# A change to a kernel

A Trainium2 kernel in raw Bass. Each change is traced through the code before it is run; then its result is given, and at the end why.

## The inputs

From the reference program:

~~~python
D_MODEL = 1024
BATCH = 1
SEQ = 1024
DEPTH = 1
DEC_BATCH = 8
DEC_SEQ = 1
PAST_LEN = 2048
PAGE_SIZE = 128
HEAD_DIM = 64
RET_WIDTH = D_MODEL // 2
RET_HEADS = RET_WIDTH // HEAD_DIM
NSA_WIDTH = D_MODEL - RET_WIDTH
NSA_HEADS = NSA_WIDTH // HEAD_DIM
NSA_KV_HEADS = 2
NSA_GROUP = NSA_HEADS // NSA_KV_HEADS
KV_WIDTH = NSA_KV_HEADS * HEAD_DIM
MIX_WIDTH = RET_WIDTH + NSA_WIDTH
N_BRANCH = 3
IN_SPLITS = (RET_WIDTH, RET_WIDTH, RET_WIDTH, RET_WIDTH, NSA_WIDTH,
             KV_WIDTH, KV_WIDTH, KV_WIDTH, KV_WIDTH, KV_WIDTH, KV_WIDTH,
             NSA_HEADS * N_BRANCH)
IN_WIDTH = 4 * RET_WIDTH + NSA_WIDTH + 6 * KV_WIDTH + NSA_HEADS * N_BRANCH
D_FF = 4 * D_MODEL
CMP_BLOCK = 64
CMP_HIDDEN = HEAD_DIM
N_SELECT = 16
WINDOW = 512
Q_BLOCK = 128
RET_CHUNK = 128
ROPE_BASE = 10000.0
EPS = 1e-6
NEG = -1e30
SCALE = HEAD_DIM ** -0.5
kernel_name = 'hymba_retnet_nsa_step'
~~~

The reference program's inputs, by name, type and shape:

~~~text
x_prompt: float32 [1, 1024, 1024]
x_sample: float32 [8, 1, 1024]
state_ret: float32 [1, 8, 8, 64, 64]
cache_cmp_k: float32 [1, 160, 128, 2, 64]
cache_cmp_v: float32 [1, 160, 128, 2, 64]
cache_sel_k: float32 [1, 160, 128, 2, 64]
cache_sel_v: float32 [1, 160, 128, 2, 64]
cache_win_k: float32 [1, 8, 512, 2, 64]
cache_win_v: float32 [1, 8, 512, 2, 64]
page_table: int32 [8, 16]
ln_pre_mix: float32 [1, 1024]
w_in: float32 [1, 1024, 3352]
ret_gn_w: float32 [1, 512]
cmp_pos_k: float32 [1, 64, 64]
cmp_w1_k: float32 [1, 64, 64, 64]
cmp_w2_k: float32 [1, 64, 64]
cmp_pos_v: float32 [1, 64, 64]
cmp_w1_v: float32 [1, 64, 64, 64]
cmp_w2_v: float32 [1, 64, 64]
w_o: float32 [1, 1024, 1024]
ln_post_mix: float32 [1, 1024]
ln_pre_ffn: float32 [1, 1024]
w_up: float32 [1, 1024, 4096]
w_down: float32 [1, 4096, 1024]
ln_post_ffn: float32 [1, 1024]
~~~

## The kernel

This version passes the check below. Parts that the changes do not touch are left out, as marked.

~~~python
import math
from contextlib import ExitStack
import numpy as np
import concourse.bass as bass
from concourse import mybir
ALU = mybir.AluOpType
ACT = mybir.ActivationFunctionType
AX = mybir.AxisListType
F32 = mybir.dt.float32
F32R = mybir.dt.float32r
BF16 = mybir.dt.bfloat16
I32 = mybir.dt.int32
P = 128
D_MODEL, SEQ, DEC = 1024, 1024, 8
HD = 64
RH, NH, G, R = 8, 8, 2, 4
# ... lines 17 to 23 left out
TOK = SEQ + DEC
TN = TOK // 3
KT = D_MODEL // P
NB = SEQ // P
NPG = PAST // PAGE
# ... lines 29 to 31 left out
ROWS = DEC * NH
CP = 40
_COLS = [("ident", P), ("center", P), ("ones", P), ("causal", P), ("winlow", P),
         ("cos", TOK), ("sin", TOK), ("inner", RH * P), ("qdec", 4 * P), ("kdec", RH), ("cdec", 4),
         ("gamma", 4), ("cmpbias", NB * CP), ("cmpvalid", NB * CP),
# ... lines 37 to 46 left out
def constants():
# ... lines 48 to 75 left out
    place = np.arange(CP)
# ... lines 77 to 79 left out
    put("cmpvalid", ok)
    row = np.arange(ROWS)
    own = row[:, None] // R == np.arange(DEC * G)[None, :]
# ... lines 83 to 85 left out
    put("earlier", np.broadcast_to(nu[None, None, :] < nu[None, :, None], (ROWS, NBLK, NBLK)))
    put("ownrow", row[:, None] // NH == np.arange(DEC)[None, :])
    put("headrows", row[:, None] // R == row[None, :] // R)
# ... lines 89 to 97 left out
class Stage(ExitStack):
# ... lines 99 to 102 left out
    def semaphore(self, name):
        self.taken.append(self.nc.alloc_semaphore(name=f"{self.tag}_{name}"))
# ... lines 105 to 108 left out
class Memory:
    def __init__(self, nc):
# ... lines 111 to 118 left out
        self.gate_tok = self.place("gate_tok", [P, NB + 1, 24], F32, o + 416)
# ... lines 120 to 123 left out
        self.ring = o
# ... lines 125 to 152 left out
        self.kcpT = self.place("cmp_kT_prompt", [P, G, CP], F32, lo + 2048)
        self.vcs = self.place("cmp_v_decoded", [P, 4, P], F32, lo + 2400 - 32)
        self.vcp = self.place("cmp_v_prompt", [CP, P], F32, lo + 4416)
# ... lines 156 to 160 left out
    def place(self, name, shape, dt, offset):
        return self.nc.alloc_sbuf_tensor_at(name, shape, dt, offset=offset)
    def const_at(self, name):
        return (int(self.const_base) + CO[name][0] * 4 + 31) // 32 * 32
    def c(self, name, rows=P):
        lo, hi = CO[name]
        return self.const[0:rows, lo:hi]
# ... lines 168 to 174 left out
class Stream:
    def __init__(self, ctx, m, ps, x_hi=None, x_lo=None):
        self.m, self.ps = m, ps
# ... lines 178 to 184 left out
    def load(self, sp, n, slot, src):
        sp.wait_ge(self.lo_ready, n + 1)
        sp.dma_start(self.m.wraw[slot][:], src).then_inc(self.raw_loaded[slot], 16)
# ... lines 188 to 191 left out
    def reduce_lo(self, dve, n, slot, half):
        dve.wait_ge(self.raw_loaded[slot], half * 16 + 16)
        dve.wait_ge(self.hi_ready, n + 1)
        dve.tensor_tensor(self.m.wlo[slot][:], self.m.wraw[slot][:], self.m.whi[slot][:].bitcast(F32),
                          ALU.subtract).then_inc(self.lo_ready, 1)
# ... lines 197 to 227 left out
def stage_prepare(nc, m, ps, io):
    with Stage(nc, "prep") as ctx:
# ... lines 230 to 234 left out
        rstd_ready, scaled, turned = s("rstd_ready"), s("scaled"), s("turned")
# ... lines 236 to 248 left out
        def _(sp):
# ... lines 250 to 256 left out
        def _(pool):
            pool.dma_start(xs[:], io["x_sample"][:, 0, :]).then_inc(xs_loaded, 16)
            for i, w in enumerate(("ln_pre_mix", "ln_post_mix", "ln_pre_ffn", "ln_post_ffn", "ret_gn_w")):
                src = io[w][0, :].rearrange("(k p) -> k p", p=P)
                pool.dma_start(lnrows[8 * i:8 * i + src.shape[0], :], src).then_inc(ln_loaded, 16)
# ... lines 262 to 267 left out
        def _(act):
            act.wait_ge(xs_loaded, 16)
            act.activation(junk[0:DEC, :], xs[:], ACT.Square, accum_out=sums[0:DEC, NB:NB + 1]).then_inc(squares, 1)
            for t in range(NB):
# ... lines 272 to 274 left out
                act.activation(junk[:], x[:, t, :], ACT.Square, accum_out=sums[:, t:t + 1]).then_inc(squares, 1)
# ... lines 276 to 289 left out
        def _(dve):
            for h in range(2):
                part = slice(4 * h, 4 * h + 4)
                dve.wait_ge(squares, 4 * h + 5)
                dve.tensor_scalar(rstd[:, part], sums[:, part], 1.0 / D_MODEL, EPS, ALU.mult, ALU.add).then_inc(mean_ready, 1)
                dve.wait_ge(root_ready, h + 1)
                dve.reciprocal(rstd[:, part], rstd[:, part]).then_inc(rstd_ready, 1)
                dve.wait_ge(rstd_ready, h + 1)
                for t in range(4 * h, 4 * h + 4):
                    dve.tensor_scalar(x[:, t, :], x[:, t, :], rstd[:, t:t + 1], None, ALU.mult).then_inc(scaled, 1)
            dve.tensor_scalar(rstd[0:DEC, NB:NB + 1], sums[0:DEC, NB:NB + 1], 1.0 / D_MODEL, EPS, ALU.mult,
                              ALU.add).then_inc(mean_ready, 1)
            dve.wait_ge(root_ready, 3)
            dve.reciprocal(rstd[0:DEC, NB:NB + 1], rstd[0:DEC, NB:NB + 1]).then_inc(rstd_ready, 1)
            dve.wait_ge(rstd_ready, 3)
            dve.tensor_scalar(xs[:], xs[:], rstd[0:DEC, NB:NB + 1], None, ALU.mult).then_inc(scaled, 1)
            for u, (kt, h) in enumerate(units):
                dve.wait_ge(hi_done, u + 1)
                cols = span(h)
                dve.scalar_tensor_tensor(m.lo[:, kt, cols], ps[:, u % 6, 0:cols.stop - cols.start],
                                         m.lnT[:, kt:kt + 1], m.hi[:, kt, cols].bitcast(F32),
                                         ALU.mult, ALU.subtract).then_inc(lo_done, 1)
# ... lines 312 to 315 left out
        def _(pe):
# ... lines 317 to 319 left out
            for u, (kt, h) in enumerate(units):
                if u >= 6:
                    pe.wait_ge(lo_done, u - 5)
                if h < 2:
                    pe.wait_ge(scaled, 4 * h + 4)
# ... lines 325 to 327 left out
                else:
                    pe.wait_ge(scaled, NB + 1)
# ... lines 330 to 332 left out
def stage_project(nc, m, ps, io):
    with Stage(nc, "proj") as ctx:
# ... lines 335 to 385 left out
        def _(sp):
# ... lines 387 to 389 left out
        def _(pe):
# ... lines 391 to 525 left out
        def _(act):
# ... lines 527 to 530 left out
            for turn, slot in slots:
# ... lines 532 to 565 left out
                elif slot == 11:
# ... lines 567 to 569 left out
                    for e, (part, wide) in enumerate(((rs[:, 0:2 * NB], vT[j % 2][:, 0:SEQ].rearrange("p (a f) -> p a f", f=HD)),
                                                      (rs[0:DEC, 2 * NB:], kv_dec[:, 0, :].rearrange("p (a f) -> p a f", f=HD)))):
                        act.wait_ge(rstd_ready, 2 * j + e + 1)
                        act.activation(wide, part.unsqueeze(2).broadcast_to(list(wide.shape)), ACT.Copy).then_inc(rstd_wide, 1)
# ... lines 574 to 583 left out
        def _(dve):
            def rope(j, x, t):
# ... lines 586 to 591 left out
                for a in range(4):
                    rows, to = slice(32 * a, 32 * a + 32), slice(32 * (a ^ 1), 32 * (a ^ 1) + 32)
                    dve.tensor_tensor(tmp[to], tile[rows], m.c("sin")[rows, chunk(t)], ALU.mult).then_inc(crossed, 1)
                dve.wait_ge(crossed, 4 * k + 4)
                dve.tensor_tensor(tile, tile, m.c("cos")[:, chunk(t)], ALU.mult).then_inc(roped, 1)
                dve.wait_ge(roped, 2 * k + 1)
                dve.tensor_tensor(tile, tile, tmp[:], ALU.add).then_inc(roped, 1)
            def decay_q(j):
# ... lines 600 to 602 left out
                dve.tensor_tensor(qd[:].rearrange("p (b n) -> p b n", n=P), qT[j % 2][:, 0:SEQ].rearrange("p (b n) -> p b n", n=P),
                                  m.c("qdec")[:, j * P:(j + 1) * P].unsqueeze(1).broadcast_to([P, NB, P]),
                                  ALU.mult).then_inc(q_decayed, 1)
            def make_diag(j):
                dve.wait_ge(dec_copied, j + 1)
                dve.tensor_tensor(v_diag[:], kv_dec[:, 1:2, :].broadcast_to([DEC, DEC, P]),
                                  m.c("ident")[0:DEC, 0:DEC].unsqueeze(2).broadcast_to([DEC, DEC, P]),
                                  ALU.mult).then_inc(diag_made, 1)
            def make_states(j):
                if j:
                    dve.wait_ge(state_stored, 64 * j)
                for i in range(NB):
# ... lines 615 to 619 left out
                    else:
                        dve.wait_ge(state_made, 8 * j + i)
                        dve.scalar_tensor_tensor(states[:, i, :], states[:, i - 1, :], m.c("cdec")[:, j:j + 1],
                                                 kv, ALU.mult, ALU.add).then_inc(state_made, 1)
            def make_dec_state(j):
                dve.wait_ge(state_loaded, 32 * j + 32)
                dve.wait_ge(outer_made, j + 1)
                dve.scalar_tensor_tensor(s_new[:], s_in[:], m.c("gamma")[:, j:j + 1],
                                         ps[:, 3, :].rearrange("p (b f) -> p b f", f=HD), ALU.mult, ALU.add).then_inc(dec_state, 1)
            def mask(j, pair):
# ... lines 630 to 632 left out
                dve.tensor_tensor(aT[pair % 2][:], ps[:, 3:5, 0:2 * P].rearrange("p a (b n) -> p a b n", n=P),
                                  m.c("inner")[:, j * 2 * P:(j + 1) * 2 * P].rearrange("p (a n) -> p a n", n=P).unsqueeze(2)
                                  .broadcast_to([P, 2, 2, P]), ALU.mult).then_inc(scores_masked, 1)
            def gate(j, t):
# ... lines 637 to 639 left out
                dve.scalar_tensor_tensor(m.mixT[:, j, chunk(t)], ps[:, 3 + t % 2, 0:TN], m.lnT[:, 32 + j:33 + j],
                                         m.mixT[:, 4 + j, chunk(t)], ALU.mult, ALU.mult).then_inc(gated, 1)
            def rstd(j):
                parts = ((rs[:, 0:2 * NB], ps[:, 6, 0:2 * NB]), (rs[0:DEC, 2 * NB:], ps[0:DEC, 6, 2 * NB:2 * NB + 2]))
                dve.wait_ge(var_made, j + 1)
                for part, var in parts:
                    dve.tensor_scalar(part, var, EPS, None, ALU.add).then_inc(var_in, 1)
                for e, (part, var) in enumerate(parts):
                    dve.wait_ge(root_done, 2 * j + e + 1)
                    dve.reciprocal(part, part).then_inc(rstd_ready, 1)
            def norm(j):
                dve.wait_ge(rstd_turned, j + 1)
                dve.wait_ge(gated, 3 * j + 3)
                for cols, bank in ((slice(SEQ, TOK), 5), (slice(0, 512), 3), (slice(512, SEQ), 4)):
                    tile = m.mixT[:, j, cols]
                    dve.tensor_tensor(tile, tile, ps[:, bank, 0:cols.stop - cols.start], ALU.mult).then_inc(normed, 1)
# ... lines 656 to 685 left out
            for c in range(7):
# ... lines 687 to 698 left out
                src = blocks(ps[:, 3:5, :])
                if c == 6:
                    dve.tensor_copy(m.gate_tok[:, 0:NB, :], src[:, :, P - 24:P]).then_inc(feat_copied, 1)
                    dve.tensor_copy(m.gate_tok[0:DEC, NB, :], ps[0:DEC, 5, P - 24:P]).then_inc(feat_copied, 1)
                else:
                    if c == 4:
                        dve.wait_ge(sk_stored, 32)
                    dve.tensor_copy(toks[c][:, 0:NB, :], src).then_inc(feat_copied, 1)
                    dve.tensor_copy(toks[c][0:DEC, NB, :], ps[0:DEC, 5, 0:P]).then_inc(feat_copied, 1)
        @block.gpsimd
        def _(pool):
# ... lines 710 to 739 left out
def load_pages(nc, eng, table, first, count, cache, slab_page, sem):
    for i in range(0, count, 4):
        _, pages = nc.values_load_multi_w_load_instructions(
# ... lines 743 to 746 left out
def stage_cache(nc, m, ps, io):
    with Stage(nc, "cache") as ctx:
# ... lines 749 to 768 left out
        A, W = m.A, m.M + 4 * TOK * 4
        slabs = [m.place("slab0_pages", [P, 73, P], F32, A), m.place("slab1_pages", [P, 64, P], F32, A + 73 * 512)]
        slab = [a[:].rearrange("p q (g d) -> p (q g) d", g=G) for a in slabs]
        w1 = [m.place("w1_k", [P, HD, HD], F32, m.ring), m.place("w1_v", [P, HD, HD], F32, W)]
        o = m.ring + 16384
# ... lines 774 to 779 left out
        bias = m.small[:, 32:34]
# ... lines 781 to 783 left out
        pc = m.place("dec_p_cmp", [ROWS, 4 * P], F32, A + 68128)
        dc = m.place("dec_const", [ROWS, DW], F32, m.ring)
        qz = m.place("dec_q_by_batch", [P, DEC, ROWS], F32, m.ring + 6432)
        o_row = m.place("dec_out_row", [ROWS, P], F32, m.ring + 6432)
# ... lines 788 to 801 left out
        assert o + 2528 <= m.ring + 24576
# ... lines 803 to 806 left out
        SECOND_BANK = (4, 7)
# ... lines 808 to 837 left out
        def wait_loaded(eng, loaded, at, times):
            for who, (_, count) in SHARES.items():
# ... lines 840 to 842 left out
        def _(sp):
# ... lines 844 to 852 left out
            sp.dma_start(scratch, m.gate_tok[0:DEC, NB, :]).then_inc(gates_out, 16)
# ... lines 854 to 869 left out
        def _(pool):
# ... lines 871 to 886 left out
        def _(pe):
            def first_product(n):
# ... lines 889 to 895 left out
                for who, (_, count) in ROUND_SHARES.items():
# ... lines 897 to 970 left out
            for i in range(24):
                src = pc[:, (i - 20) * P:(i - 19) * P] if i >= 20 else p[:, i * P + (i >= NPG):(i + 1) * P + (i >= NPG)]
                last = pe.transpose(ps[:, i // 8, (i % 8) * ROWS:(i % 8 + 1) * ROWS], src, m.c("ident")[0:ROWS, 0:ROWS])
# ... lines 974 to 994 left out
        def _(act):
# ... lines 996 to 999 left out
            for n, (kv, r) in enumerate(rounds):
# ... lines 1001 to 1017 left out
                for h in range(2):
                    src = ps[:, SECOND_BANK[h], :]
                    if kv == 0:
                        act.activation(m.kcsT[0:HD, (2 * r + h) * P:(2 * r + h + 1) * P], src[0:HD, 0:128], ACT.Copy, scale=0.5).then_inc(second_out, 1)
                        if r == 0:
                            for b in range(2):
                                act.activation(m.kcpT[b * HD:(b + 1) * HD, :, 32 * h:32 * h + NB],
                                               src[0:HD, 128:144].rearrange("p (n g) -> p g n", g=G), ACT.Copy, scale=0.5).then_inc(second_out, 1)
                    else:
                        for b in range(2):
                            act.activation(m.vcs[:, 2 * r + h, b * HD:(b + 1) * HD], src[:, 0:HD], ACT.Copy, scale=0.5).then_inc(second_out, 1)
                        if r == 0:
                            act.activation(m.vcp[32 * h:32 * h + NB, :], src[32 * h:32 * h + NB, HD:3 * HD], ACT.Copy, scale=0.5).then_inc(second_out, 1)
            act.wait_ge(cmp_dve, 3)
            act.activation(pc[:], pc[:], ACT.Exp, bias=col[:, 1:2], accum_out=col[:, 2:3]).then_inc(cmp_exp, 1)
# ... lines 1033 to 1044 left out
            act.activation(p[:, 0:PAST + 1], p[:, 0:PAST + 1], ACT.Exp, bias=col[:, 6:7], accum_out=col[:, 8:9]).then_inc(soft_exp, 1)
            act.wait_ge(soft_dve, 11)
            act.activation(p[:, PAST + 1:], p[:, PAST + 1:], ACT.Exp, bias=col[:, 7:8], accum_out=col[:, 9:10]).then_inc(soft_exp, 1)
# ... lines 1048 to 1058 left out
        def _(dve):
# ... lines 1060 to 1062 left out
            def gelu(n):
# ... lines 1064 to 1067 left out
                if r == 0:
                    dve.tensor_tensor(bias[:, kv:kv + 1], own[:, 144:145], other[:, 144:145], ALU.add).then_inc(bias_ready, 1)
                    dve.wait_ge(bias_ready, kv + 1)
                dve.scalar_tensor_tensor(xh[:, 0:w], own[:, 0:w], bias[:, kv:kv + 1], other[:, 0:w], ALU.add, ALU.add).then_inc(hidden_in, 1)
                dve.wait_ge(hidden_in, n + 1)
                dve.tensor_tensor(uh[:, 0:w], xh[:, 0:w], xh[:, 0:w], ALU.mult).then_inc(gelu_dve, 1)
                dve.wait_ge(gelu_dve, 4 * n + 1)
                dve.tensor_scalar(uh[:, 0:w], uh[:, 0:w], 0.044715, 1.0, ALU.mult, ALU.add).then_inc(gelu_dve, 1)
                dve.wait_ge(gelu_dve, 4 * n + 2)
                dve.tensor_tensor(uh[:, 0:w], uh[:, 0:w], xh[:, 0:w], ALU.mult).then_inc(gelu_dve, 1)
# ... lines 1078 to 1080 left out
                dve.scalar_tensor_tensor(hid[:, 0:w], uh[:, 0:w], 1.0, xh[:, 0:w], ALU.add, ALU.mult).then_inc(gelu_dve, 1)
            spread_w1(0)
            for h in range(NH):
                src = m.nqT[(h % 2) * HD:(h % 2 + 1) * HD, h // 2, SEQ:TOK]
                dve.tensor_copy(qc[:, :, h], src).then_inc(q_ready, 1)
# ... lines 1086 to 1093 left out
            for h in range(NH):
                g = h // R
                src = m.nqT[(h % 2) * HD:(h % 2 + 1) * HD, h // 2, SEQ:TOK]
                flat = qz[g * HD:(g + 1) * HD].rearrange("p b r -> p (b r)")
                dve.tensor_copy(flat[:, h:h + (ROWS + NH) * (DEC - 1) + 1:ROWS + NH], src).then_inc(q_ready, 1)
# ... lines 1099 to 1111 left out
            step.done(dve.tensor_tensor(pc[:], ps[0:ROWS, 7, :], take("ownblocks"), ALU.add))
            copy_k(5, 6)
            step.fence(dve)
            step.done(dve.tensor_reduce(col[:, 0:1], pc[:], AX.X, ALU.max))
            copy_k(6, 7)
            step.fence(dve)
            step.done(dve.tensor_scalar(col[:, 1:2], col[:, 0:1], -1.0, None, ALU.mult))
            copy_k(7, 9)
            dve.wait_ge(cmp_exp, 1)
            dve.reciprocal(col[:, 3:4], col[:, 2:3]).then_inc(soft_dve, 1)
            copy_k(9, 10)
            dve.wait_ge(soft_dve, 1)
            step.done(dve.tensor_scalar(pc[:], pc[:], col[:, 3:4], None, ALU.mult))
            copy_k(10, 11)
            step.fence(dve)
            step.done(dve.tensor_tensor(halves[:], pc[:, 0:256], pc[:, 256:512], ALU.add))
            copy_k(11, 12)
            step.fence(dve)
            step.done(dve.tensor_reduce(imp[:, 0, :].rearrange("p (h q) -> p h q", h=2),
                                        halves[:].rearrange("p (h b q g) -> p h q b g", h=2, b=4, g=G), AX.XY, ALU.add))
# ... lines 1132 to 1136 left out
            mine = imp[:, 1, :].unsqueeze(2).broadcast_to([ROWS, NBLK, NBLK])
            others = imp[:, 1, :].unsqueeze(1).broadcast_to([ROWS, NBLK, NBLK])
# ... lines 1139 to 1143 left out
            step.done(dve.tensor_tensor(eq[:], eq[:], take("earlier").rearrange("p (i j) -> p i j", j=NBLK), ALU.mult))
            copy_k(24, 25)
            step.fence(dve)
            step.done(dve.tensor_tensor(gt[:], gt[:], eq[:], ALU.add))
            copy_k(25, 26)
            step.fence(dve)
            step.done(dve.tensor_reduce(imp[:, 2, :], gt[:], AX.X, ALU.add))
            copy_k(26, 27)
            step.fence(dve)
            step.done(dve.tensor_scalar(imp[:, 3, :], imp[:, 2, :], NSEL - 0.5, NEG, ALU.is_gt, ALU.mult))
# ... lines 1154 to 1157 left out
            for c in (0, 2, 1, 3):
# ... lines 1159 to 1162 left out
                soft.done(dve.tensor_tensor(p[:, cols].rearrange("p (q h t) -> p q h t", q=4, h=2),
                                            scores.rearrange("p (q h t) -> p q h t", q=4, h=2),
                                            imp[:, 3, :].rearrange("p (h q) -> p q h", h=2)[:, 4 * c:4 * c + 4].unsqueeze(3)
                                            .broadcast_to([ROWS, 4, 2, CB]), ALU.add))
# ... lines 1167 to 1169 left out
            soft.done(dve.memset(p[:, PAST + 1:PAST + 2], NEG))
            soft.fence(dve)
            soft.done(dve.tensor_reduce(col[:, 4:5], p[:, 0:PAST + 1], AX.X, ALU.max))
            soft.fence(dve)
            soft.done(dve.tensor_scalar(col[:, 6:7], col[:, 4:5], -1.0, None, ALU.mult))
            soft.done(dve.tensor_reduce(col[:, 5:6], p[:, PAST + 1:], AX.X, ALU.max))
            soft.fence(dve)
            soft.done(dve.tensor_scalar(col[:, 7:8], col[:, 5:6], -1.0, None, ALU.mult))
            soft.done(dve.tensor_scalar(pc[:], pc[:], gates[:, 0:1], None, ALU.mult))
            for w, cols in enumerate((slice(0, PAST + 1), slice(PAST + 1, PAST + WIN + 2))):
                dve.wait_ge(soft_exp, w + 1)
                soft.done(dve.reciprocal(col[:, 10 + w:11 + w], col[:, 8 + w:9 + w]))
                soft.fence(dve)
                soft.done(dve.tensor_scalar(p[:, cols], p[:, cols], col[:, 10 + w:11 + w], gates[:, 1 + w:2 + w], ALU.mult, ALU.mult))
                soft.fence(dve)
                soft.done(dve.tensor_scalar(pn[:, w, :], take("ownrow"), p[:, cols.stop - 1:cols.stop], None, ALU.mult))
            for n, (k, hi, lo) in enumerate(((m.selkT, m.sel_hi, m.sel_lo), (m.winkT, m.win_hi, m.win_lo))):
                dve.wait_ge(keys_hi, n + 1)
                dve.tensor_tensor(lo[:, :, 0:SEQ], k[:, :, 0:SEQ], hi[:].bitcast(F32), ALU.subtract).then_inc(keys_lo, 1)
            out = Steps(out_dve)
            for i in range(2):
                dve.wait_ge(odd_out, i + 1)
                out.done(dve.tensor_tensor(o_sum[:, 4 * i:4 * i + 4, :], o_odd[:, 4 * i:4 * i + 4, :],
                                           ps[0:ROWS, 5 + i, :].rearrange("p (b f) -> p b f", f=P), ALU.add))
            out.fence(dve)
            out.done(dve.tensor_tensor(o_sum[:], o_sum[:], take("ownrow").unsqueeze(2).broadcast_to([ROWS, DEC, P]), ALU.mult))
            out.fence(dve)
            out.done(dve.tensor_reduce(o_row[:], o_sum[:].rearrange("p b f -> p f b"), AX.X, ALU.add))
            out.fence(dve)
            out.done(dve.tensor_tensor(o_row[:], o_row[:], ps[0:ROWS, 4, 0:P], ALU.add))
            dve.wait_ge(out_turned, 1)
            for h in range(NH):
                g = h // R
                dve.tensor_copy(m.mixT[(h % 2) * HD:(h % 2 + 1) * HD, 4 + h // 2, SEQ:TOK],
                                ps[g * HD:(g + 1) * HD, 3, h:ROWS:NH]).then_inc(placed, 1)
def stage_attend(nc, m, ps, io):
    with Stage(nc, "att") as ctx:
        s = ctx.semaphore
# ... lines 1208 to 1213 stand in the diff
        PW = SEQ + WIN + P + CP
# ... lines 1215 to 1220 stand in the diff
        sel_hi, win_hi, sel_lo, win_lo = m.sel_hi, m.win_hi, m.sel_lo, m.win_lo
        pT = [m.place(f"att_pT{i}", [P, 13, R, P], F32, m.A + 26624 * i) for i in range(2)]
        pcT = [m.place(f"att_p_cmpT{i}", [CP, R, P], F32, m.A + 53248 + 2048 * i) for i in range(2)]
        ORDER = [NB - 1 - n for n in range(NB)]
        steps = [(i, g, r) for i in ORDER for g in range(G) for r in range(R)]
        KW = WIN // P + 1
        def window(i):
            return max(0, i - KW + 1), i + 1
        groups, first_group = [], []
        for k, (i, g, r) in enumerate(steps):
            n = i + 1 + min(i + 1, KW)
            first_group.append(len(groups))
            groups += [(k, a, min(a + 4, n)) for a in range(0, n, 4)]
        first_group.append(len(groups))
        def block_cols(i, a):
            return slice(a * P, (a + 1) * P) if a <= i else slice(SEQ + (a - i - 1) * P, SEQ + (a - i) * P)
        block = ctx.enter_context(nc.Block())
        @block.sync
        def _(sp):
            sp.dma_start(m.w_first[:], io["w_o"][0].rearrange("(kt p) n -> p kt n", p=P)[:, :, 0:P]).then_inc(first_loaded, 16)
            sp.wait_ge(first_loaded, 16)
        @block.tensor
        def _(pe):
            def keys(bank, g, a, w, hi, lo, q):
                for n, k in enumerate((hi, lo)):
                    if w == P:
                        last = pe.matmul(ps[:, bank, 0:2 * P].rearrange("p (a n) -> p a n", n=P), q,
                                         k[:, g, a:a + P].unsqueeze(1).broadcast_to([P, 2, P]), start=(n == 0), stop=(n == 1))
                    else:
                        last = pe.matmul(ps[:, bank, 0:w], q, k[:, g, a:a + w], start=(n == 0), stop=(n == 1))
                return last
            def sel_keys(k):
                i, g, r = steps[k]
                h = g * R + r
                q = q_split[i % 2][:, h // 2, h % 2, :]
# ... lines 1256 to 1262 stand in the diff
                          skip_group_check=True).then_inc(sel_scores, 1)
            def group_blocks(i, g):
                for x in range(R):
                    h = g * R + x
                    pe.matmul(ps[:, 3, 256 + x * CP:256 + (x + 1) * CP], q_split[i % 2][:, h // 2, h % 2, :].bitcast(F32), m.kcpT[:, g, :],
                              start=(i < KW - 1 and x == 0), stop=True, skip_group_check=True)
                return pe.matmul(ps[:, 3, 256:256 + R * CP].rearrange("p (a n) -> p a n", n=CP), m.ident_bf[:],
                                 bias_bf[:, i, :].unsqueeze(1).broadcast_to([P, R, CP]), start=False, stop=True, skip_group_check=True)
            def other_keys(k):
                i, g, r = steps[k]
# ... lines 1273 to 1279 stand in the diff
                    if a == lo and i >= KW - 1:
                        pe.matmul(ps[:, 2, 0:P], m.ident_bf[:], m.winlow_bf[:], start=False, stop=True, skip_group_check=True)
                    if a + 4 >= hi:
# ... lines 1283 to 1294 stand in the diff
                        pe.wait_ge(copied, n - 1)
                    for x in range(a, b):
                        last = pe.transpose(ps[:, 4 + n % 2, (x - a) * P:(x - a + 1) * P], p[k % 3][:, block_cols(i, x)], m.c("ident"))
# ... lines 1298 to 1303 stand in the diff
                        last = pe.transpose(ps[0:CP, 6 + grp % 2, x * P:(x + 1) * P], pcm[grp % 2][:, x, :], m.c("ident"))
                    last.then_inc(cmp_turned, 1)
            def output(grp, part):
                i, g, _ = steps[grp * R]
                n = i + 1 + min(i + 1, KW)
                lo, _ = window(i)
                if part == 0:
                    pe.wait_ge(copied, first_group[(grp + 1) * R])
                    pe.wait_ge(cmp_copied, grp + 1)
                rows = slice(g * HD, (g + 1) * HD)
                out = [ps[e * HD:(e + 1) * HD, 6 + grp % 2, :] for e in range(2)]
                pairs = (n + 2) // 2
                first, end = 2 * (pairs * part // 4), min(2 * (pairs * (part + 1) // 4), n + 1)
                for y in range(first, end):
                    if y == 0:
                        last = pe.matmul(out[1], m.vcp[:, rows], pcT[grp % 2][:], start=True, stop=False)
                    else:
                        x = y - 1
                        v = m.sv_tok[:, x, rows] if x <= i else m.wv_tok[:, lo + x - i - 1, rows]
                        last = pe.matmul(out[x % 2], v, pT[grp % 2][:, x, :, :], start=(x == 0), stop=(x >= n - 2))
                if part == 3:
                    last.then_inc(out_made, 1)
            pe.wait_ge(casts, 1)
            for k in range(len(steps) + 6):
                if k < len(steps):
                    sel_keys(k)
                if 2 <= k < len(steps) + 2:
                    turn(k - 2)
                if k < len(steps):
                    other_keys(k)
                if k >= R + 2:
                    output((k - 2) // R - 1, (k - 2) % R)
        @block.scalar
        def _(act):
            def split_q(n):
                i = ORDER[n]
                for e in range(2):
                    rows = slice(e * HD, (e + 1) * HD)
                    act.activation(q_split[i % 2][rows, :, e, :], m.nqT[rows, :, i * P:(i + 1) * P], ACT.Copy).then_inc(q_hi, 1)
            split_q(0)
            for k in range(len(steps) + 2):
                if k % 8 == 2 and k // 8 + 1 < NB:
                    split_q(k // 8 + 1)
                if k >= 2:
                    t = k - 2
                    for n in range(first_group[t], first_group[t + 1]):
                        _, a, b = groups[n]
                        act.wait_ge(turned, n + 1)
                        if t % R == 0 and t // R >= 2:
                            act.wait_ge(out_made, t // R - 1)
                        act.activation(pT[(t // R) % 2][:, a:b, t % R, :],
                                       ps[:, 4 + n % 2, 0:(b - a) * P].rearrange("p (a n) -> p a n", n=P), ACT.Copy).then_inc(copied, 1)
                    if t % R == R - 1:
                        grp = t // R
                        act.wait_ge(cmp_turned, grp + 1)
                        act.activation(pcT[grp % 2][:], ps[0:CP, 6 + grp % 2, :].rearrange("p (a n) -> p a n", n=P), ACT.Copy).then_inc(cmp_copied, 1)
                if k < len(steps):
                    i, g, r = steps[k]
# ... lines 1362 to 1380 stand in the diff
                i = ORDER[n]
                for e in range(2):
                    rows, other = slice(e * HD, (e + 1) * HD), slice((1 - e) * HD, (2 - e) * HD)
# ... lines 1384 to 1389 stand in the diff
                if grp:
                    dve.wait_ge(out_copied, 2 * grp)
                dve.tensor_copy(half[:], ps[HD:P, 6 + grp % 2, :].rearrange("p (a n) -> p a n", n=P)).then_inc(half_out, 1)
                dve.wait_ge(half_out, grp + 1)
                for e in range(2):
                    dve.tensor_tensor(m.mixT[e * HD:(e + 1) * HD, 4 + 2 * g:6 + 2 * g, i * P:(i + 1) * P],
                                      ps[0:HD, 6 + grp % 2, :].rearrange("p (a e n) -> p e a n", e=2, n=P)[:, e],
                                      half[:].rearrange("p (a e) n -> p e a n", e=2)[:, e], ALU.add).then_inc(out_copied, 1)
            dve.tensor_copy(bias_bf[:], m.c("cmpbias").rearrange("p (a n) -> p a n", n=CP)).then_inc(casts, 1)
            split_q(0)
            for k in range(len(steps) + 2):
                if k < len(steps):
                    i, g, r = steps[k]
# ... lines 1403 to 1426 stand in the diff
                    i, g, r = steps[k]
# ... lines 1428 to 1434 stand in the diff
            add_halves(len(steps) // R - 1)
def tail_tiles():
    tiles = [("o", 0, n, (c,)) for c in range(3) for n in range(KT)]
    for q in range(QUARTERS):
        tiles += [("up", q, n, (0,)) for n in range(KT)] if q == 0 else []
        tiles += [("up", q, n, (0, 1, 2) if q else (1, 2)) for n in range(KT)]
        if q < QUARTERS - 1:
            tiles += [("down", q, n, (0, 1, 2)) for n in range(KT)]
        else:
            tiles += [("down", q, n, (c,)) for c in range(3) for n in range(KT)]
    units = [(p, c) for p, tile in enumerate(tiles) for c in tile[3]]
    return tiles, units
def stage_tail(nc, m, ps, io, h_rows):
    with Stage(nc, "tail") as ctx:
        s = ctx.semaphore
        raw_loaded = [s(f"raw_loaded{i}") for i in range(4)]
        hi_ready, lo_ready, unit_done, o_evacuated, evacuated = s("w_hi_ready"), s("w_lo_ready"), s("unit_done"), s("o_evacuated"), s("evacuated")
        mix_hi, mix_lo, squared, summed = s("mix_hi"), s("mix_lo"), s("squared"), s("summed")
        x_loaded, x_turned = [s(f"x_loaded{c}") for c in range(3)], s("x_turned")
        totals, mean, root, inverse, diagonal, spread = s("totals"), s("mean"), s("root"), s("inverse"), s("diagonal"), s("spread")
        normed, h_ready, n_hi, n_lo, h_squared, h_summed, h_copied = (
            s(n) for n in ("normed", "h_ready", "n_hi", "n_lo", "h_squared", "h_summed", "h_copied"))
        h_totals, h_mean, h_root, h_inverse, h_diagonal, h_spread, rstd_ready = (
            s(n) for n in ("h_totals", "h_mean", "h_root", "h_inverse", "h_diagonal", "h_spread", "rstd_ready"))
        h_stored, h_loaded = [s(f"h_stored{c}") for c in range(3)], [s(f"h_loaded{c}") for c in range(3)]
        f_squared, f_hi, f_lo = s("f_squared"), s("f_hi"), s("f_lo")
        y_squared, y_summed, y_normed, y_ready = s("y_squared"), s("y_summed"), s("y_normed"), s("y_ready")
        y_totals, y_mean, y_root, y_inverse, y_diagonal, y_spread = (
            s(n) for n in ("y_totals", "y_mean", "y_root", "y_inverse", "y_diagonal", "y_spread"))
        y_turned, y_copied, stored = s("y_turned"), s("y_copied"), s("stored")
        last_stored = s("last_stored")
        tiles, units = tail_tiles()
        NU = len(units)
        first_unit = [next(u for u, (p, c) in enumerate(units) if p == n) for n in range(len(tiles))]
        last_unit = [max(u for u, (p, c) in enumerate(units) if p == n) for n in range(len(tiles))]
        rounds_at = {last_unit[p - 2] + 1: p for p in range(2, len(tiles))}
        FIRST = 4
        raw_slot = [FIRST if p == 0 else p % 4 if p < 3 * KT else p % 2 for p in range(len(tiles))]
        raw_use = [raw_slot[:p + 1].count(raw_slot[p]) for p in range(len(tiles))]
# ... lines 1474 to 1526 left out
        def _(sp):
# ... lines 1528 to 1530 left out
            for p, (what, q, n, _) in enumerate(tiles):
# ... lines 1532 to 1537 left out
                if what == "o":
                    src = w_o[:, :, cols]
                elif what == "up":
                    src = w_up[:, :, q * D_MODEL + n * P:q * D_MODEL + (n + 1) * P]
                else:
                    src = w_down[:, q * KT:(q + 1) * KT, cols]
                sp.dma_start(wraw[raw_slot[p]][:], src).then_inc(raw_loaded[raw_slot[p]], 16)
# ... lines 1545 to 1554 left out
        def _(pool):
# ... lines 1556 to 1586 left out
        def _(pe):
# ... lines 1588 to 1595 left out
            def sum_h(grp):
                pe.wait_ge(h_squared, 4 * grp + 4)
                if grp % 2 == 0 and grp:
                    pe.wait_ge(h_copied, grp // 2)
                for i in range(4):
                    last = pe.matmul(ps[32 * i:32 * i + 32, 7, 0:TN], ones[:, 0:32], hsq[(4 * grp + i) % 5][:], start=(grp % 2 == 0),
                                     stop=(grp % 2 == 1), skip_group_check=True)
# ... lines 1603 to 1662 left out
            for u, (p, c) in enumerate(units):
# ... lines 1664 to 1669 left out
                what, q, n, _ = tiles[p]
# ... lines 1671 to 1696 left out
        def _(act):
# ... lines 1698 to 1706 left out
            def evacuate(u):
                p, c = units[u]
                what, q, n, _ = tiles[p]
# ... lines 1710 to 1792 left out
        def _(dve):
            def reduce_lo(p):
# ... lines 1795 to 1797 left out
                dve.tensor_tensor(m.wlo[p % 2][:], wraw[raw_slot[p]][:], m.whi[p % 2][:].bitcast(F32), ALU.subtract).then_inc(lo_ready, 1)
            def split(n):
                c, a = n // 4, n % 4
                dve.wait_ge(mix_hi, n + 1)
                dve.tensor_tensor(m.lo[:, 2 * a:2 * a + 2, chunk(c)], m.mixT[:, 2 * a:2 * a + 2, chunk(c)],
                                  m.hi[:, 2 * a:2 * a + 2, chunk(c)].bitcast(F32), ALU.subtract).then_inc(mix_lo, 1)
            def evacuate(u):
                p, c = units[u]
                what, q, n, _ = tiles[p]
                if what == "o":
# ... lines 1808 to 1810 left out
                    if n:
                        dve.tensor_tensor(acc[c % 2][:], acc[c % 2][:], msq[n % 2][:], ALU.add).then_inc(summed, 1)
                    return
                dve.wait_ge(unit_done, u + 1)
                if what == "up":
# ... lines 1816 to 1820 left out
                    dve.scalar_tensor_tensor(r[k % 3][:], ps[:, u % 3, 0:TN], 0.0, m.rstd_ffn[:, chunk(c)], ALU.max, ALU.mult).then_inc(evacuated, 1)
                elif q == 0:
                    dve.tensor_copy(y[:, n, chunk(c)], ps[:, u % 3, 0:TN]).then_inc(evacuated, 1)
                else:
                    dve.tensor_tensor(y[:, n, chunk(c)], y[:, n, chunk(c)], ps[:, u % 3, 0:TN], ALU.add).then_inc(evacuated, 1)
            def hidden_lo(u):
# ... lines 1827 to 1829 left out
                dve.tensor_tensor(flo[:, n, chunk(c)], f[k % 3][:], fhi[:, n, chunk(c)].bitcast(F32), ALU.subtract).then_inc(f_lo, 1)
            def add_y_square(u):
# ... lines 1832 to 1835 left out
                if n:
                    dve.tensor_tensor(y_acc[c % 2][:], y_acc[c % 2][:], ysq[n % 2][:], ALU.add).then_inc(y_summed, 1)
            def on_diagonal(d, n):
                return dve.tensor_tensor(d[:], m.c("ident", SUB)[:, 0:SUB].unsqueeze(1).broadcast_to([SUB, 4, SUB]),
                                         small(n).unsqueeze(2).broadcast_to([SUB, 4, SUB]), ALU.mult)
            def behind_chunk(k, j):
                if j == 1 and k < 3:
                    dve.wait_ge(totals, k + 1)
                    dve.tensor_scalar(small(0), ps[0:SUB, 6, 0:4], 1.0 / D_MODEL, EPS, ALU.mult, ALU.add).then_inc(mean, 1)
                    dve.wait_ge(root, k + 1)
                    dve.reciprocal(small(0), small(0)).then_inc(inverse, 1)
                    dve.wait_ge(inverse, k + 1)
                    on_diagonal(diag, 0).then_inc(diagonal, 1)
                if j == 2 and k:
                    dve.wait_ge(h_totals, k)
                    dve.tensor_scalar(small(1), ps[0:SUB, 6, 4:8], 1.0 / (32 * D_MODEL), EPS, ALU.mult, ALU.add).then_inc(h_mean, 1)
                    dve.wait_ge(h_root, k)
                    dve.reciprocal(small(1), small(1)).then_inc(h_inverse, 1)
                    dve.wait_ge(h_inverse, k)
                    on_diagonal(h_diag, 1).then_inc(h_diagonal, 1)
            def residual(c, kt):
# ... lines 1857 to 1860 left out
                dve.scalar_tensor_tensor(hT[:, kt, cols], hT[:, kt, cols], m.lnT[:, 8 + kt:9 + kt], ps[:, 5, 0:TN],
                                         ALU.mult, ALU.mult).then_inc(normed, 1)
                dve.wait_ge(normed, g + 1)
                dve.wait_ge(x_turned, g + 1)
                dve.tensor_tensor(hT[:, kt, cols], hT[:, kt, cols], ps[:, 3 + g % 2, 0:TN], ALU.add).then_inc(h_ready, 1)
            def normed_lo(c, kt):
                cols = chunk(c)
                dve.wait_ge(n_hi, KT * c + kt + 1)
                dve.scalar_tensor_tensor(m.lo[:, kt, cols], hT[:, kt, cols], m.lnT[:, 16 + kt:17 + kt], m.hi[:, kt, cols].bitcast(F32),
                                         ALU.mult, ALU.subtract).then_inc(n_lo, 1)
            def y_inverse_root(c):
                dve.wait_ge(y_totals, c + 1)
                dve.tensor_scalar(small(2), ps[0:SUB, 6, 8:12], 1.0 / D_MODEL, EPS, ALU.mult, ALU.add).then_inc(y_mean, 1)
                dve.wait_ge(y_root, c + 1)
                dve.reciprocal(small(2), small(2)).then_inc(y_inverse, 1)
                dve.wait_ge(y_inverse, c + 1)
                on_diagonal(y_diag, 2).then_inc(y_diagonal, 1)
            def finish_y(c, kts):
                cols = chunk(c)
                for kt in kts:
# ... lines 1881 to 1883 left out
                    dve.scalar_tensor_tensor(y[:, kt, cols], y[:, kt, cols], m.lnT[:, 24 + kt:25 + kt], ps[:, 5, 0:TN],
                                             ALU.mult, ALU.mult).then_inc(y_normed, 1)
                for kt in kts:
                    dve.wait_ge(y_normed, KT * c + kt + 1)
                    dve.tensor_tensor(y[:, kt, cols], y[:, kt, cols], m.h_again[:, kt, cols], ALU.add).then_inc(y_ready, 1)
# ... lines 1889 to 1928 left out
        ps = ctx.enter_context(nc.psum_tensor("psum", [P, 8, 512], F32))
# ... lines 1930 to 1946 left out
def kernel(**inputs):
# ... lines 1948 to 1953 left out
    for name in _INS:
        a = _np.ascontiguousarray(inputs[name])
        arrays[f"in_{name}"] = a
        io[name] = nc.dram_tensor(f"in_{name}", a.shape, _mybir.dt.from_np(a.dtype), kind="ExternalInput").ap()
    arrays["in_const"], arrays["in_dec_const"] = constants()
    io["const"] = nc.dram_tensor("in_const", (P, CW), F32, kind="ExternalInput").ap()
    io["dec_const"] = nc.dram_tensor("in_dec_const", (ROWS, DW), F32, kind="ExternalInput").ap()
    for name, shape in _OUTS:
        io[name] = nc.dram_tensor(f"out_{name}", shape, F32, kind="ExternalOutput").ap()
    build(nc, io)
    r = _run(nc, [arrays], core_ids=[0])
    return tuple(r.results[0][f"out_{name}"] for name, _ in _OUTS)
~~~

## The check

Each version is built for the chip and then run in the instruction-level simulator with its race detector on. The run must end, and the outputs must be finite and agree with the reference within bounds. A version can fail by a data race, a semaphore race, a deadlock, NaN or inf, wrong values, a read of memory that it has not written, or a refusal by the build. The simulator fills memory that was never written with NaN and refuses most reads of bytes that still belong to an earlier tile.

## Change 1, to the kernel above

~~~diff
--- before.py
+++ after.py
@@ -1208,6 +1208,8 @@
         casts, sel_scores, win_scores, maxima = s("casts"), s("sel_scores"), s("win_scores"), s("maxima")
         exps, coef, scaled = s("exps"), s("coef"), s("scaled")
         first_loaded = s("first_loaded")
+        blk_scores, blk_steps, blk_exps, blk_coef, blk_scaled = (
+            s("blk_scores"), s("blk_steps"), s("blk_exps"), s("blk_coef"), s("blk_scaled"))
         q_hi, q_lo, half_out = s("q_hi"), s("q_lo"), s("half_out")
         turned, copied = s("turned"), s("copied")
         cmp_turned, cmp_copied, out_made, out_copied = s("cmp_turned"), s("cmp_copied"), s("out_made"), s("out_copied")
@@ -1215,6 +1217,7 @@
         p = [m.place(f"att_p{i}", [P, PW], F32, m.ring + 6816 * i) for i in range(3)]
         pcm = [m.place(f"att_p_cmp{i}", [P, R, CP], F32, m.ring + 20448 + 640 * i) for i in range(2)]
         col = m.place("att_columns", [P, 3, 12], F32, m.ring + 21728)
+        blk = [m.place(f"att_block_columns{i}", [P, 4, R], F32, m.ring + 22528 + 64 * i) for i in range(2)]
         bias_bf = m.place("att_cmp_bias", [P, NB, CP], BF16, m.ring + 21888)
         q_split = [m.place(f"att_q_split{i}", [P, NH // 2, 2, P], F32R, m.A + 57344 + 4096 * i) for i in range(2)]
         half = m.place("att_out_half", [HD, 4, P], F32, m.A + 65536)
@@ -1256,7 +1259,7 @@
                 if g == 0 and r == 0:
                     pe.wait_ge(q_lo, 2 * ORDER.index(i) + 2)
                 if k:
-                    pe.wait_ge(exps, 3 * k - 2)
+                    pe.wait_ge(exps, 2 * k - 1)
                 for a in range(0, (i + 1) * P, 512):
                     keys(a // 512, g, a, min(512, (i + 1) * P - a), sel_hi, sel_lo, q)
                 pe.matmul(ps[:, i // 4, (i % 4) * P:(i % 4 + 1) * P], m.ident_bf[:], m.causal_bf[:], start=False, stop=True,
@@ -1273,7 +1276,7 @@
                 h = g * R + r
                 q = q_split[i % 2][:, h // 2, h % 2, :]
                 if k:
-                    pe.wait_ge(exps, 3 * k)
+                    pe.wait_ge(exps, 2 * k)
                 lo, hi = window(i)
                 for a in range(lo, hi, 4):
                     last = keys(2 + (a - lo) // 4, g, a * P, min(hi - a, 4) * P, win_hi, win_lo, q)
@@ -1283,12 +1286,14 @@
                         at = hi - 1 - lo
                         last = pe.matmul(ps[:, 2 + at // 4, (at % 4) * P:(at % 4 + 1) * P], m.ident_bf[:], m.causal_bf[:],
                                   start=False, stop=True, skip_group_check=True)
+                last.then_inc(win_scores, 1)
                 if r == 0:
-                    last = group_blocks(i, g)
-                last.then_inc(win_scores, 1)
+                    if k:
+                        pe.wait_ge(blk_steps, 4 * (k // R) - 2)
+                    group_blocks(i, g).then_inc(blk_scores, 1)
             def turn(k):
                 i, g, r = steps[k]
-                pe.wait_ge(scaled, 3 * (k + 1))
+                pe.wait_ge(scaled, 2 * (k + 1))
                 for n in range(first_group[k], first_group[k + 1]):
                     _, a, b = groups[n]
                     if n >= 2:
@@ -1298,6 +1303,7 @@
                     last.then_inc(turned, 1)
                 if r == R - 1:
                     grp = k // R
+                    pe.wait_ge(blk_scaled, grp + 1)
                     if grp >= 2:
                         pe.wait_ge(out_copied, 2 * (grp - 1))
                     for x in range(R):
@@ -1362,19 +1368,18 @@
                     grp = k // R
                     if k >= 3:
                         act.wait_ge(turned, first_group[k - 2])
-                    if k >= 2 * R and r == 0:
-                        act.wait_ge(cmp_turned, grp - 1)
                     c = col[:, k % 3, :]
-                    act.wait_ge(maxima, 3 * k + 1)
+                    act.wait_ge(maxima, 2 * k + 1)
                     w = (i + 1) * P
                     act.activation(p[k % 3][:, 0:w], ps[:, 0:2, :].rearrange("p a n -> p (a n)")[:, 0:w], ACT.Exp,
                                    bias=c[:, 1:2], accum_out=c[:, 4:5]).then_inc(exps, 1)
-                    act.wait_ge(maxima, 3 * k + 3)
+                    act.wait_ge(maxima, 2 * k + 2)
                     w = min(i + 1, KW) * P
                     act.activation(p[k % 3][:, SEQ:SEQ + w], ps[:, 2:4, :].rearrange("p a n -> p (a n)")[:, 0:w], ACT.Exp,
                                    bias=c[:, 2:3], accum_out=c[:, 5:6]).then_inc(exps, 1)
-                    act.activation(pcm[grp % 2][:, r, :], ps[:, 3, 256 + r * CP:256 + (r + 1) * CP], ACT.Exp, bias=c[:, 0:1],
-                                   accum_out=c[:, 3:4]).then_inc(exps, 1)
+                    if r == 0:
+                        act.wait_ge(blk_steps, 4 * grp + 2)
+                        act.activation(pcm[grp % 2][:], pcm[grp % 2][:], ACT.Exp).then_inc(blk_exps, 1)
         @block.vector
         def _(dve):
             def split_q(n):
@@ -1384,6 +1389,30 @@
                     dve.wait_ge(q_hi, 2 * n + e + 1)
                     dve.tensor_tensor(q_split[i % 2][other, :, e, :], m.nqT[rows, :, i * P:(i + 1) * P],
                                       q_split[i % 2][rows, :, e, :].bitcast(F32), ALU.subtract).then_inc(q_lo, 1)
+            def over_blocks(x):
+                return x.unsqueeze(2).broadcast_to([P, R, CP])
+            def shift_blocks(grp):
+                b, src = blk[grp % 2], ps[:, 3, 256:256 + R * CP].rearrange("p (a n) -> p a n", n=CP)
+                dve.wait_ge(blk_scores, grp + 1)
+                if grp >= 2:
+                    dve.wait_ge(blk_scaled, grp - 1)
+                    dve.wait_ge(cmp_turned, grp - 1)
+                dve.tensor_reduce(b[:, 0, :], src, AX.X, ALU.max).then_inc(blk_steps, 1)
+                dve.wait_ge(blk_steps, 4 * grp + 1)
+                dve.tensor_tensor(pcm[grp % 2][:], src, over_blocks(b[:, 0, :]), ALU.subtract).then_inc(blk_steps, 1)
+            def scale_blocks(grp):
+                i, g, _ = steps[grp * R]
+                b = blk[grp % 2]
+                dve.wait_ge(blk_exps, grp + 1)
+                dve.tensor_reduce(b[:, 1, :], pcm[grp % 2][:], AX.X, ALU.add).then_inc(blk_steps, 1)
+                dve.wait_ge(blk_steps, 4 * grp + 3)
+                dve.reciprocal(b[:, 2, :], b[:, 1, :]).then_inc(blk_steps, 1)
+                dve.wait_ge(blk_steps, 4 * grp + 4)
+                dve.scalar_tensor_tensor(b[:, 3, :], b[:, 2, :], m.c("cmpvalid")[:, i * CP:i * CP + 1],
+                                         m.gate_tok[:, i, 3 * g * R:3 * (g + 1) * R].rearrange("p (a n) -> p a n", n=3)[:, :, 0],
+                                         ALU.mult, ALU.mult).then_inc(blk_coef, 1)
+                dve.wait_ge(blk_coef, grp + 1)
+                dve.tensor_tensor(pcm[grp % 2][:], pcm[grp % 2][:], over_blocks(b[:, 3, :]), ALU.mult).then_inc(blk_scaled, 1)
             def add_halves(grp):
                 i, g, _ = steps[grp * R]
                 dve.wait_ge(out_made, grp + 1)
@@ -1403,24 +1432,24 @@
                     c = col[:, k % 3, :]
                     dve.wait_ge(sel_scores, k + 1)
                     if k >= 3:
-                        dve.wait_ge(scaled, 3 * (k - 2))
+                        dve.wait_ge(scaled, 2 * (k - 2))
                     dve.tensor_reduce(c[:, 1:2], ps[:, 0:2, :].rearrange("p a n -> p (a n)")[:, 0:(i + 1) * P], AX.X, ALU.max, negate=True).then_inc(maxima, 1)
                 if 1 <= k <= len(steps):
                     t = k - 1
                     i, g, r = steps[t]
                     h = g * R + r
                     c = col[:, t % 3, :]
-                    dve.wait_ge(exps, 3 * (t + 1))
-                    dve.reciprocal(c[:, 6:9], c[:, 3:6]).then_inc(coef, 1)
+                    dve.wait_ge(exps, 2 * (t + 1))
+                    dve.reciprocal(c[:, 7:9], c[:, 4:6]).then_inc(coef, 1)
                     dve.wait_ge(coef, 2 * t + 1)
-                    dve.tensor_tensor(c[:, 9:12], c[:, 6:9], m.gate_tok[:, i, 3 * h:3 * h + 3], ALU.mult).then_inc(coef, 1)
+                    dve.tensor_tensor(c[:, 10:12], c[:, 7:9], m.gate_tok[:, i, 3 * h + 1:3 * h + 3], ALU.mult).then_inc(coef, 1)
                     dve.wait_ge(coef, 2 * t + 2)
                     w = (i + 1) * P
                     dve.tensor_scalar(p[t % 3][:, 0:w], p[t % 3][:, 0:w], c[:, 10:11], None, ALU.mult).then_inc(scaled, 1)
                     w = min(i + 1, KW) * P
                     dve.tensor_scalar(p[t % 3][:, SEQ:SEQ + w], p[t % 3][:, SEQ:SEQ + w], c[:, 11:12], None, ALU.mult).then_inc(scaled, 1)
-                    pc = pcm[(t // R) % 2][:, r, :]
-                    dve.scalar_tensor_tensor(pc, pc, c[:, 9:10], m.c("cmpvalid")[:, i * CP:(i + 1) * CP], ALU.mult, ALU.mult).then_inc(scaled, 1)
+                    if r == 0:
+                        scale_blocks(t // R)
                 if k % 8 == 3 and k // 8 + 1 < NB:
                     split_q(k // 8 + 1)
                 if k < len(steps):
@@ -1428,7 +1457,8 @@
                     c = col[:, k % 3, :]
                     dve.wait_ge(win_scores, k + 1)
                     dve.tensor_reduce(c[:, 2:3], ps[:, 2:4, :].rearrange("p a n -> p (a n)")[:, 0:min(i + 1, KW) * P], AX.X, ALU.max, negate=True).then_inc(maxima, 1)
-                    dve.tensor_reduce(c[:, 0:1], ps[:, 3, 256 + r * CP:256 + (r + 1) * CP], AX.X, ALU.max, negate=True).then_inc(maxima, 1)
+                    if r == 0:
+                        shift_blocks(k // R)
                 if k % R == 2 and k >= 2 * R + 2:
                     add_halves(k // R - 2)
             add_halves(len(steps) // R - 2)
~~~

### Trace

1. The hunks in order.
 - Semaphores: adds `blk_scores`, `blk_steps`, `blk_exps`, `blk_coef`, `blk_scaled`.
 - Memory: adds two `blk` tiles of [P, 4, R] F32 at ring + 22528 and + 64.
 - `sel_keys`: wait `3 * k - 2` becomes `2 * k - 1`.
 - `other_keys`: wait becomes `2 * k`; `win_scores` is raised before `group_blocks`, which now waits on `blk_steps` and raises `blk_scores` (PSUM bank 3).
 - `turn`: `scaled` counts by 2; a `blk_scaled` wait is added.
 - ACT: the `cmp_turned` wait goes, `maxima` counts by 2, and one in-place Exp of `pcm` runs per group.
 - DVE: adds `shift_blocks` and `scale_blocks`; per-step coefficients narrow to columns 7:9 and 10:12; the block maximum and block scaling leave the step.

2. Space. `bias_bf` is 8 * 40 * 2 = 640 bytes, from 21888 to 22528. Each `blk` is 4 * 4 * 4 = 64 bytes, so the two end at 22656. `col` ends at 21728 + 144 = 21872. Nothing overlaps, and `assert o + 2528 <= m.ring + 24576` shows a ring region of at least that reach. Closed.

3. Do the column meanings survive? Sums land in c[4] and c[5], reciprocals in c[7] and c[8], and products with gates 3h+1 and 3h+2 in c[10] and c[11], which are the columns that the two `tensor_scalar` lines read. For blocks, `gate_tok[:, i, 12g:12g+12]` viewed as [P, 4, 3] at index 0 gives gate 3h for four heads. Each operand of the `scalar_tensor_tensor` is [P, 4], with a [P, 1] scalar. Closed.

4. Is one `cmpvalid` column enough? The old line multiplied by 40 columns; the new one takes `i * CP`, which is place 0. `kcpT[..., 32 * h:32 * h + NB]` puts half 0 of page 0 there, apparently the earliest block. If that block is valid, invalid places carry a bias near -1e30 and Exp gives 0. If it is invalid, every place should be invalid and the scalar zeroes the row. The lines that build `ok` are left out, but the printed layout supports this.

5. Exp without a bias: `shift_blocks` first subtracts the row maximum, so arguments are at most 0. A sum is at least 1, so the reciprocal is finite. The subtraction has one PSUM input and one SBUF input, within the Vector rule.

6. Counts. Step k adds two to `exps`: selection at 2k+1, window at 2k+2. `sel_keys(k)` needs the selection Exp of k-1, which is 2k-1; `other_keys(k)` needs 2k. `maxima` runs 2k+1, 2k+2. `scaled` reaches 2(k+1) after step k. `blk_steps` has 4grp+1 and +2 in the shift, then +3 and +4 in the scale, all raised by DVE in program order with waits between. The waits agree with these counts.

7. Deadlock? For grp = 1 (k = 4), PE waits `blk_steps` 2, from DVE iteration 0. DVE then waits `blk_scores` 2. For grp = 2 (k = 8), DVE waits `cmp_turned` 1, raised by `turn(3)` at PE iteration 5. `turn(3)` needs `blk_scaled` 1, from DVE iteration 1. ACT's block Exp waits `blk_steps` 4grp+2, raised in the same DVE iteration after the window maximum. For the last group, 15, the scale falls at iteration 61 and `turn(63)` later. No cycle.

8. `pcm` reuse: the removed ACT wait guarded a write over tiles still being transposed. Now DVE writes first, behind `dve.wait_ge(cmp_turned, grp - 1)`, and ACT follows through `blk_steps`. Ordered.

9. Which engines are in bank 3, and when? The first step has i = ORDER[0] = 7, so `window(7)` is (3, 8). `keys(2 + (a - lo) // 4, ...)` writes a = 3 into bank 2, and a = 7 into bank 3 columns 0:128. The causal matmul has at = 4, also bank 3. Block scores use bank 3 columns 256:416. The columns are disjoint, but the Trainium skill's PSUM page says that two engines in one bank and quadrant at once collide, disjoint columns and read against read included.

10. Question: does PE still write bank 3 after it releases DVE? The code has `last.then_inc(win_scores, 1)`, then `group_blocks(i, g)`. At k = 0 no wait stands between them, so PE goes straight into five matmuls on bank 3, columns 256:416. DVE passes `dve.wait_ge(win_scores, k + 1)` and reduces `ps[:, 2:4, :]` over min(8, 5) * 128 = 640 columns, the last 128 of them in bank 3. Nothing orders the two. In the old code `last = group_blocks(i, g)` came first and carried the increment. At k = 4 the wait is `blk_steps` 2, long met, so the overlap recurs.

11. Question: does ACT share bank 3 with DVE? After the window maximum raises `maxima` to 2k+2, ACT starts the window Exp over the same 640 columns. DVE goes on to `shift_blocks`, whose `tensor_reduce` and subtract read bank 3. ACT no longer waits for the block maximum; the old count `3 * k + 3` made it do so. At k = 0 only `blk_scores` 1 holds DVE, and PE raises that without reference to ACT. This is a second unordered pair.

12. Question: can PE at r = 1 write bank 3 under the shift? `other_keys(1)` waits `exps` 2, the window Exp of step 0, which does not wait on `blk_steps`. `turn` is not called at k = 1. The window matmul with start=True may therefore meet the shift's reads. It clears only written-bits, not data, so block values would survive; the conflict is access to the bank. Groups with i of 3 or less put the window in bank 2 alone, so only i = 7 to 4 suffer.

13. Byte by byte, the accesses are ordered: block columns are rewritten only after `blk_steps` 4grp - 2, and window columns only after `exps` 2k. A detector that looks only at bytes would let this through and the values would agree.

14. Weighing: counts, shapes, space and arithmetic hold. The fault met first is step 10, at the very first step of the stage, where PE writes bank 3 while DVE reads it, released by the early `win_scores`; steps 11 and 12 add two more unordered pairs in that bank. The forecast is a data race of the PSUM bank kind. The remaining doubt is whether the detector judges by bank or by byte.

Verdict before the run: it fails with a data race (chance of passing: 24 in 100).

### Result

The version failed with a data race.

~~~text
PsumBankConflict: PSUM bank conflict (core 0): DVE READ(psum) and the earlier PE WRITE(psum) both use PSUM bank 3, partitions 0-31, and nothing orders them: the earlier instruction is PE instruction #3507 and engine DVE is only synchronized with PE instructions through #3502.
Prior Instruction I-9604 :  PE Matmult out=[dt.float32@psum_set+1792:[[4096, 128], [1, 160]]] in=[dt.bfloat16@att_cmp_bias_9572_set+280:[[320, 128], [0, 4], [1, 40]], dt.bfloat16@ident_bf_53_set:[[128, 128], [1, 128]]] start_tensor_calc=False stop_tensor_calc=True tile_size=(128, 128) tile_position=(0, 0)  update:S[att_blk_scores]++1
Current Instruction I-12120 : DVE TensorReduce wait:S[att_win_scores]>=1 out=[dt.float32@att_columns_9569_set+2:[[36, 128], [1, 1]]] in=[dt.float32@psum_set+1024:[[4096, 128], [1, 640]]] op=AluOpType.max axis=AxisListType.X negate=True  update:S[att_maxima]++1
~~~

## Trying a fix

Step 10 found this fault: PE #3507 is the bias matmul ending `group_blocks`, raising `att_blk_scores`; the DVE read of 640 columns waits only `att_win_scores` >= 1, covering PE through #3502. The repair must delay `win_scores` past the block matmuls and keep `shift_blocks` clear of the window Exp and matmuls of steps 11 and 12.

~~~diff
--- before.py
+++ after.py
@@ -1209,6 +1209,6 @@
         exps, coef, scaled = s("exps"), s("coef"), s("scaled")
         first_loaded = s("first_loaded")
-        blk_scores, blk_steps, blk_exps, blk_coef, blk_scaled = (
-            s("blk_scores"), s("blk_steps"), s("blk_exps"), s("blk_coef"), s("blk_scaled"))
+        blk_steps, blk_exps, blk_coef, blk_scaled = (
+            s("blk_steps"), s("blk_exps"), s("blk_coef"), s("blk_scaled"))
         q_hi, q_lo, half_out = s("q_hi"), s("q_lo"), s("half_out")
         turned, copied = s("turned"), s("copied")
@@ -1287,9 +1287,9 @@
                         last = pe.matmul(ps[:, 2 + at // 4, (at % 4) * P:(at % 4 + 1) * P], m.ident_bf[:], m.causal_bf[:],
                                   start=False, stop=True, skip_group_check=True)
-                last.then_inc(win_scores, 1)
                 if r == 0:
                     if k:
                         pe.wait_ge(blk_steps, 4 * (k // R) - 2)
-                    group_blocks(i, g).then_inc(blk_scores, 1)
+                    last = group_blocks(i, g)
+                last.then_inc(win_scores, 1)
             def turn(k):
                 i, g, r = steps[k]
@@ -1394,5 +1394,4 @@
             def shift_blocks(grp):
                 b, src = blk[grp % 2], ps[:, 3, 256:256 + R * CP].rearrange("p (a n) -> p a n", n=CP)
-                dve.wait_ge(blk_scores, grp + 1)
                 if grp >= 2:
                     dve.wait_ge(blk_scaled, grp - 1)
@@ -1457,7 +1456,7 @@
                     c = col[:, k % 3, :]
                     dve.wait_ge(win_scores, k + 1)
-                    dve.tensor_reduce(c[:, 2:3], ps[:, 2:4, :].rearrange("p a n -> p (a n)")[:, 0:min(i + 1, KW) * P], AX.X, ALU.max, negate=True).then_inc(maxima, 1)
                     if r == 0:
                         shift_blocks(k // R)
+                    dve.tensor_reduce(c[:, 2:3], ps[:, 2:4, :].rearrange("p a n -> p (a n)")[:, 0:min(i + 1, KW) * P], AX.X, ALU.max, negate=True).then_inc(maxima, 1)
                 if k % R == 2 and k >= 2 * R + 2:
                     add_halves(k // R - 2)
~~~

`win_scores` now follows every bank 3 write of its step. With the shift ahead of the window maximum, `maxima` 2k+2 follows both shift reads, so the window Exp comes after them, and `exps` 2k+2 holds the next step's PE writes. Counts stay the same. The `cmp_turned` wait now precedes `maxima`, but it needs only turns that PE has already passed, so no cycle arises. Remaining doubts: a left-out tile at ring + 22528 and the unprinted `ok`. A pass is likely. Chance of passing: 85 in 100.

The patched version passed the check.

The run confirms the repair in the simulator; the patched version was not run on a chip. The patch cures the fault and keeps one block softmax per group. It gives up the overlap of the window Exp with the shift at `r == 0`, even for i of 3 or less, where the window lies in bank 2 alone. The pass clears the forecast's doubts about left-out lines for this run only. The swap of shift and maximum was not tested alone. Delaying `win_scores` was not the only way to order the reported pair: by the code, a DVE wait for `blk_scores` ahead of the window maximum at `r == 0` would order it too.

## Why change 1 failed

The rule that decides the case is the one on the Trainium skill's PSUM page: accesses by two engines must be ordered by bank and quadrant, not only by bytes. Before the change, `last = group_blocks(i, g)` carried the window increment, so DVE read after the block matmuls. The count `3 * k + 3` held ACT behind the block maximum, and `3 * k` held the next step's PE writes behind the block Exp.

A run on a chip could go wrong where the two accesses overlap in time: the PSUM page records a TensorE write against a VectorE read in one bank and quadrant, disjoint columns included, as raising `PSUM_COLLISION` with mostly wrong read data.

The trace in hindsight. The forecast was right, and step 10 decided it. One detail of step 9 is false: for a = 7 the width is P, so `keys` takes its `w == P` branch and writes `ps[:, bank, 0:2 * P]`, columns 0:256 of bank 3, not 0:128. Those columns are still disjoint from 256:416, so the conclusion stands.

The trace left out one more pair: with the early `win_scores`, ACT's window Exp could also read bank 3 while PE was still in `group_blocks`, since DVE's window maximum released it without counting those matmuls. The restored increment orders that pair too.

Step 4 rested on the left-out lines that build `ok`; the patched version keeps the single column, so its pass speaks for that column on these inputs. Step 14's doubt, bank or byte, is settled: bank. The pairs of steps 11 and 12 are not in the message; in the patched version the shift runs before the window maximum, so `maxima` at 2k+2 orders ACT after it, and `exps` orders the next step's PE writes.

To carry over. When a change moves a semaphore increment ahead of later matmuls, or splits one increment into two, check every waiter's whole access by PSUM bank and quadrant against each access of another engine that its waits no longer cover, reads included, even where columns are disjoint.
